# A change to a kernel

A Trainium2 kernel in Tile for eight cores. Each change is traced through the code before it is run; then its result is given, and at the end why.

## The inputs

From the reference program:

~~~python
D_MODEL = 1024
BATCH = 1
SEQ = 512
DEPTH = 2
N_A_LAYERS = DEPTH // 2
N_B_LAYERS = DEPTH - N_A_LAYERS
D_SSM = D_MODEL
SSM_GROUP = 16
N_GROUPS = D_SSM // SSM_GROUP
STATE = 64
N_HEADS = 16
HEAD_DIM = 64
D_ATT = N_HEADS * HEAD_DIM
D_FF = 2816
CONV_W = 3
Q_BLOCK = 128
EPS = 1e-6
DT_MIN = 1e-3
DT_MAX = 1e-1
kernel_name = "yoco_s5_stickbreaking_convffn"
_drawn_inputs = setup_float32
def setup_float32(seed: int = 0) -> dict:
    key = jax.random.key(0)
    ks = jax.random.split(key, 24)
    f32 = jnp.float32
    nrm = lambda k, shape, s: jax.random.normal(k, shape, f32) * s
    n_idx = jnp.arange(STATE, dtype=f32)
    return {
        "x": jax.random.normal(ks[0], (BATCH, SEQ, D_MODEL), f32),
        "norm_mix": 1.0 + nrm(ks[1], (DEPTH, D_MODEL), 0.02),
        "norm_ffn": 1.0 + nrm(ks[2], (DEPTH, D_MODEL), 0.02),
        "norm_kv": 1.0 + nrm(ks[3], (D_MODEL,), 0.02),
        "norm_final": 1.0 + nrm(ks[4], (D_MODEL,), 0.02),
        "ssm_w_in": nrm(ks[5], (N_A_LAYERS, D_MODEL, D_SSM), D_MODEL ** -0.5),
        "ssm_a_re": -0.5 * jnp.exp(nrm(ks[6], (N_A_LAYERS, N_GROUPS, STATE), 0.05)),
        "ssm_a_im": math.pi * n_idx + nrm(ks[7], (N_A_LAYERS, N_GROUPS, STATE), 0.01),
        "ssm_log_dt": jax.random.uniform(ks[8], (N_A_LAYERS, N_GROUPS), f32,
                                         minval=math.log(DT_MIN), maxval=math.log(DT_MAX)),
        "ssm_b_re": nrm(ks[9], (N_A_LAYERS, N_GROUPS, STATE, SSM_GROUP), (2 * SSM_GROUP) ** -0.5),
        "ssm_b_im": nrm(ks[10], (N_A_LAYERS, N_GROUPS, STATE, SSM_GROUP), (2 * SSM_GROUP) ** -0.5),
        "ssm_c_re": nrm(ks[11], (N_A_LAYERS, N_GROUPS, SSM_GROUP, STATE), (2 * STATE) ** -0.5),
        "ssm_c_im": nrm(ks[12], (N_A_LAYERS, N_GROUPS, SSM_GROUP, STATE), (2 * STATE) ** -0.5),
        "ssm_d": nrm(ks[13], (N_A_LAYERS, N_GROUPS, SSM_GROUP), 1.0),
        "ssm_w_glu": nrm(ks[14], (N_A_LAYERS, D_SSM, 2 * D_MODEL), D_SSM ** -0.5),
        "kv_w": nrm(ks[15], (D_MODEL, 2 * D_ATT), D_MODEL ** -0.5),
        "attn_w_q": nrm(ks[16], (N_B_LAYERS, D_MODEL, D_ATT), D_MODEL ** -0.5),
        "attn_w_o": nrm(ks[17], (N_B_LAYERS, D_ATT, D_MODEL), D_ATT ** -0.5),
        "ffn_w_up": nrm(ks[18], (DEPTH, D_MODEL, 2 * D_FF), D_MODEL ** -0.5),
        "ffn_conv_w": nrm(ks[19], (DEPTH, CONV_W, 1, D_FF), CONV_W ** -0.5),
        "ffn_conv_b": nrm(ks[20], (DEPTH, D_FF), 0.01),
        "ffn_w_down": nrm(ks[21], (DEPTH, D_FF, D_MODEL), D_FF ** -0.5),
    }
def setup_float32(seed=0):
    import zlib
    import numpy as np
    out = dict(_drawn_inputs(seed))
    spreads = {}
    factors = {'norm_mix': 5.397,
     'norm_ffn': 2.792,
     'norm_kv': 5.365,
     'norm_final': 2.871,
     'ssm_a_re': 8.0,
     'ssm_b_re': 3.203,
     'ssm_b_im': 3.168,
     'ssm_c_re': 3.215,
     'ssm_c_im': 3.161,
     'ffn_conv_b': 8.0}
    for name, (base, spread) in spreads.items():
        noise = np.random.default_rng([zlib.crc32(name.encode()), seed]).standard_normal(out[name].shape)
        drawn = base * np.exp(spread * noise) if base else spread * noise
        out[name] = __import__('jax').numpy.asarray(drawn.astype(out[name].dtype))
    for name, factor in factors.items():
        out[name] = (out[name] * factor).astype(out[name].dtype)
    return out
def setup_inputs():
    return {k: jnp.asarray(v).astype(jnp.bfloat16) for k, v in setup_float32(0).items()}
~~~

## The kernel

This version passes the check below. Parts that the changes do not touch are left out, as marked.

~~~python
import math
from contextlib import ExitStack
import numpy as np
import concourse.bass as bass
from concourse import mybir
G8 = [list(range(8))]
ACT = mybir.ActivationFunctionType
ALU = mybir.AluOpType
BF = mybir.dt.bfloat16
F32 = mybir.dt.float32
HF = mybir.dt.float16
AX8 = ("core_a", "core_b", "hbm")
TWO_PI = 6.2831845
MAGIC = 12582912.0
def input_shard_spec():
    return {
        "ssm_w_in": (None, None, AX8),
        "ssm_a_re": (None, AX8, None),
        "ssm_a_im": (None, AX8, None),
        "ssm_log_dt": (None, AX8),
        "ssm_b_re": (None, AX8, None, None),
        "ssm_b_im": (None, AX8, None, None),
        "ssm_c_re": (None, AX8, None, None),
        "ssm_c_im": (None, AX8, None, None),
        "ssm_d": (None, AX8, None),
        "attn_w_q": (None, None, AX8),
        "ffn_conv_w": (None, None, None, AX8),
        "ffn_conv_b": (None, AX8),
        "ffn_w_down": (None, AX8, None),
    }
def _consts():
    p = np.arange(128)
    ident = np.eye(128)
    bmask = (p[:, None] // 16 == p[None, :] // 16).astype(np.float32)
    tri = -(p[:, None] >= p[None, :]).astype(np.float32)
    ones = -np.ones((128, 128), np.float32)
    cm = (p[:, None] < p[None, :]).astype(np.float32)
    bm = np.where(cm > 0, 0.0, -60000.0)
    perm = np.zeros((128, 128))
    perm[p[:64] + 64, p[:64]] = 1
    perm[p[:64], p[:64] + 64] = -1
    tj = (p[:, None] == 32 * (p[None, :] % 4) + p[None, :] // 4).astype(np.float32)
    sel4 = (p[:, None] // 4 == p[None, :] // 4).astype(np.float32)
    b16 = np.concatenate([ident, bmask, perm, tri, ones, cm, bm, tj], 1)
    b16 = b16.astype(np.float16)
    sel32 = (p[:, None] % 32 == p[None, :] % 32).astype(np.float32)
    kv = np.tile(np.arange(9)[None, :], (128, 1))
    cv = np.tile((8 * np.arange(64))[None, :], (128, 1))
    sgn = np.where(p < 64, 1.0, -1.0)[:, None]
    even = ((p // 16) % 2 == 0).astype(np.float32)[:, None]
    hpi = np.full((128, 1), math.pi / 2)
    mhalf = np.full((128, 1), -0.5)
    f32 = np.concatenate([kv, cv, sgn, -sgn, even, 1 - even, hpi, mhalf, ident[:, 0:64], sel32, sel4], 1)
    return b16, f32.astype(np.float32)
def kernel(tc, ins, outs):
    nc = tc.nc
    out = outs[0]
    b16_np, f32_np = _consts()
    b16_d = nc.inline_tensor(b16_np, name="cst_b16")
    f32_d = nc.inline_tensor(f32_np, name="cst_f32")
    NF = f32_np.shape[1]
    pid = nc.sync.partition_id()
    with tc.sbuf_pool(name="sb", bufs=1) as sb:
        def T(shape, dt, name, tag=None, bufs=1):
            if tag is None:
                return sb.tile(shape, dt, name=name)
            return sb.tile(shape, dt, name=name, tag=tag, bufs=bufs)
        ET = mybir.EngineType
        cur = [None, None]
        stack = ExitStack()
        def scratch(name, engines=()):
            stack.close()
            if name:
                cur[0] = stack.enter_context(tc.sbuf_pool(name=name, bufs=1, reuse_waits="tile"))
                cur[1] = stack.enter_context(tc.psum_pool(name="p" + name, bufs=1, reuse_waits="tile"))
                stack.enter_context(tc.manual_schedule(engines=set(engines)))
        scratch("sc1", (ET.Pool, ET.SP, ET.PE, ET.DVE, ET.Activation))
        def S(shape, dt, name, tag=None, bufs=1):
            if tag is None:
                return cur[0].tile(shape, dt, name=name)
            return cur[0].tile(shape, dt, name=name, tag=tag, bufs=bufs)
        def PS(tag, shape=(128, 512), dt=F32, bufs=None):
            return cur[1].tile(list(shape), dt, name=tag, tag=tag, bufs=bufs or {"mm": 6, "acc": 2, "tr": 2, "b4": 1}[tag])
        V, A, P, TE, SY = nc.vector, nc.scalar, nc.gpsimd, nc.tensor, nc.sync
        cf = T([128, NF], F32, "cf")
        cb = T([128, 1024], HF, "cb")
        x0 = T([64, 1024], BF, "x0")
        ldt = T([128, 8], BF, "ldt")
        rowsA, rowsN, rowsB = T([16, 128], BF, "rowsA"), T([16, 128], BF, "rowsN"), T([8, 128], BF, "rowsB")
        bst = T([128, 2, 8, 16], BF, "bst")
        cnat = T([128, 192], BF, "cnat")
        win = T([128, 8, 128], BF, "win")
        dcol = T([128, 1], BF, "dcol")
        crow = T([8, 352], BF, "crow")
        wg = T([128, 8, 2, 128], BF, "wg")
        xtok, xT = T([128, 4, 128], BF, "xtok"), T([128, 512], BF, "xT")
        gcol, gcf = T([128, 1], BF, "gcol"), T([128, 1], F32, "gcf")
        wup = [T([128, 8, 2, 352], BF, f"wup{l}") for l in range(2)]
        wdn = [T([128, 3, 1024], BF, f"wdn{l}") for l in range(2)]
        wq = T([128, 8, 128], BF, "wq")
        wkv = T([128, 8, 2, 128], BF, "wkv")
        wo = T([128, 8, 1024], BF, "wo")
        gfin = T([128, 256], BF, "gfin")
        gnf = [T([128, 256], BF, f"gnf{l}") for l in range(2)]
        warm = T([128, 1], F32, "warm")
        V.memset(warm[:], 0.0)
        eps = T([128, 1], F32, "eps")
        V.memset(eps[:], 1e-6)
        onef = T([128, 1], F32, "onef")
        V.memset(onef[:], 1.0)
        CA = [S([128, 9, 4, 48], HF, f"CA{i}") for i in range(2)]
        mm_ = [S([128, 8, 64], HF, f"m{i}") for i in range(2)]
        rho = S([128, 8, 64], F32, "rho")
        V.memset(rho[:, :, 0:1], 0.0)
        for i in range(2):
            V.memset(CA[i][:, :, :, 16:32], 0.0)
            V.memset(mm_[i][:, :, 0:1], 0.0)
        A.dma_start(out=rowsA[0:8, :], in_=ins["ssm_a_re"][0].unsqueeze(1).to_broadcast([8, 2, 64]))
        A.dma_start(out=rowsA[8:16, :], in_=ins["ssm_a_im"][0].unsqueeze(1).to_broadcast([8, 2, 64]))
        A.dma_start(out=rowsN[:], in_=ins["norm_mix"].rearrange("l (k c) -> (l k) c", c=128))
        A.activation(warm[:], warm[:], ACT.Exp)
        P.dma_start(out=cb[:, 0:384], in_=b16_d[:, 0:384])
        P.dma_start(out=ldt[:], in_=ins["ssm_log_dt"][:, :].to_broadcast([128, 8]))
        for h in range(2):
            SY.dma_start(out=x0[32 * h:32 * h + 32, :], in_=ins["x"][0, bass.ds(pid * 32 + 256 * h, 32), :])
        P.dma_start(out=cf[:, 0:143], in_=f32_d[:, 0:143])
        bre = ins["ssm_b_re"][0].rearrange("g p h -> p g h")
        bim = ins["ssm_b_im"][0].rearrange("g p h -> p g h")
        P.dma_start(out=cnat[:, 0:64], in_=ins["ssm_c_re"][0].rearrange("g h p -> (g h) p"))
        P.dma_start(out=cnat[:, 64:128], in_=ins["ssm_c_im"][0].rearrange("g h p -> (g h) p"))
        bld = [(bst[0:64, 0], bre), (bst[64:128, 0], bim), (bst[0:64, 1], bim), (bst[64:128, 1], bre)]
        wsrc = ins["ssm_w_in"][0].rearrange("(k p) c -> p k c", p=128)
        for k in range(0, 8, 4):
            SY.dma_start(out=win[:, k:k + 4, :], in_=wsrc[:, k:k + 4, :])
            SY.dma_start(out=bld[k // 2][0], in_=bld[k // 2][1])
            SY.dma_start(out=bld[k // 2 + 1][0], in_=bld[k // 2 + 1][1])
        SY.dma_start(out=dcol[:], in_=ins["ssm_d"][0].rearrange("g h -> (g h)").unsqueeze(1))
        def after(d, gate):
            tc.add_manual_dep(d.ins, gate, mybir.DependencyInfo(mybir.DependencyClass.Sync, mybir.DependencyReason.DATA), reason="keeps the queue free for an exchange")
        def load_rest(gate):
            gsrc = ins["ssm_w_glu"][0].rearrange("(k p) c -> p k c", p=128)
            for v in (1, 0):
                for k in range(0, 8, 2):
                    d = SY.dma_start(out=wg[:, k:k + 2, v, :], in_=gsrc[:, k:k + 2, bass.ds(pid * 128 + 1024 * v, 128)])
                    if v and k == 0:
                        after(d, gate)
            SY.dma_start(out=xtok[:], in_=ins["x"][0].rearrange("(b p) c -> p b c", p=128)[:, :, bass.ds(pid * 128, 128)])
            def load_row(dst, src, eng=SY):
                for j in range(4):
                    eng.dma_start(out=dst[32 * j:32 * j + 32, :], in_=src[256 * j:256 * j + 256].unsqueeze(0).to_broadcast([32, 256]))
            def load_up(l, v, gate=None):
                src = ins["ffn_w_up"][l].rearrange("(k p) c -> p k c", p=128)
                for k, n in ((0, 2), (2, 1), (3, 2), (5, 1), (6, 2)):
                    d = SY.dma_start(out=wup[l][:, k:k + n, v, :], in_=src[:, k:k + n, bass.ds(pid * 352 + 2816 * v, 352)])
                    if gate is not None:
                        after(d, gate)
                        gate = None
            def load_down(l, gate=None):
                for i in range(3):
                    n = 128 if i < 2 else 96
                    for c in range(0, 1024, 512):
                        d = SY.dma_start(out=wdn[l][0:n, i, c:c + 512], in_=ins["ffn_w_down"][l, 128 * i:128 * i + n, c:c + 512])
                        if gate is not None:
                            after(d, gate)
                            gate = None
            load_up(0, 0)
            load_up(0, 1)
            SY.dma_start(out=gcol[:], in_=ins["norm_ffn"][0, bass.ds(pid * 128, 128)].unsqueeze(1))
            SY.dma_start(out=rowsB[0:8, :], in_=ins["norm_kv"].rearrange("(k c) -> k c", c=128))
            SY.dma_start(out=crow[0:6, :], in_=ins["ffn_conv_w"].rearrange("l t o c -> (l t o) c"))
            SY.dma_start(out=crow[6:8, :], in_=ins["ffn_conv_b"][:, :])
            def load_q(gate):
                kvs = ins["kv_w"].rearrange("(k p) c -> p k c", p=128)
                qsrc = ins["attn_w_q"][0].rearrange("(k p) c -> p k c", p=128)
                for k in range(0, 8, 2):
                    d = SY.dma_start(out=wq[:, k:k + 2, :], in_=qsrc[:, k:k + 2, :])
                    if k == 0:
                        after(d, gate)
                    SY.dma_start(out=wkv[:, k:k + 2, 0, :], in_=kvs[:, k:k + 2, bass.ds(pid * 128, 128)])
                    SY.dma_start(out=wkv[:, k:k + 2, 1, :], in_=kvs[:, k:k + 2, bass.ds(pid * 128 + 1024, 128)])
                SY.dma_start(out=cb[:, 384:1024], in_=b16_d[:, 384:1024])
                load_o(0, 5)
            def load_o(k0, k1, gate=None):
                for k in range(k0, k1):
                    for c in range(0, 1024, 512):
                        d = SY.dma_start(out=wo[:, k, c:c + 512], in_=ins["attn_w_o"][0, 128 * k:128 * k + 128, c:c + 512])
                        if gate is not None:
                            after(d, gate)
                            gate = None
            return load_row, load_up, load_down, load_q, load_o
        ident, bmask, perm, tri, mones, cmask, bneg, tjp = (cb[:, 128 * i:128 * i + 128] for i in range(8))
        kvec, cvec, sel32, sel4 = cf[:, 0:9], cf[:, 9:73], cf[:, 143:271], cf[:, 271:399]
        sgn, nsgn, mev, mod_, hpi, mhalf = (cf[:, 73 + i:74 + i] for i in range(6))
        def allgather(src, name, n, tag=None, dt=HF, stream=None):
            dst = S([128, 8, n], dt, name, tag, 3)
            with tc.collective(replica_groups=G8, shared_outs=[dst[:]], sems=1, stream=stream) as cc:
                inc = cc.remote_dma_broadcast_einops(dst[:], src, remote_sem=cc.sems[0], repeat="R p f -> S p R f")
                cc.wait_inc(cc.sems[0], inc, acquire=[dst[:]])
            return dst
        def alltoall(src, shape, pattern, name, sizes=None, tag=None, stream=None):
            dst = S(shape, HF, name, tag, 1)
            with tc.collective(replica_groups=G8, shared_outs=[dst[:]], sems=1, stream=stream) as cc:
                inc = cc.remote_dma_broadcast_einops(dst[:], src, remote_sem=cc.sems[0], rearrange=pattern, sizes=sizes)
                cc.wait_inc(cc.sems[0], inc, acquire=[dst[:]])
            return dst
        R, RN = T([128, 16], F32, "R"), T([128, 16], F32, "RN")
        pt = PS("tr")
        TE.matmul(pt[:, 0:16], rowsA[:, :], ident[0:16, 0:16], start=True, stop=True)
        V.tensor_copy(R[:], pt[:, 0:16])
        are, aim = R[:, 0:8], R[:, 8:16]
        g_nm0, g_nm1 = RN[:, 0:8], RN[:, 8:16]
        R2 = T([128, 8], F32, "R2")
        g_kv = R2[:, 0:8]
        cwt = T([128, 3, 8], F32, "cwt")
        def late_rows():
            pt = PS("tr")
            TE.matmul(pt[:, 0:8], rowsB[:, :], ident[0:8, 0:8], start=True, stop=True)
            V.tensor_copy(R2[:], pt[:, 0:8])
            pt = PS("tr")
            for i in range(3):
                n = 128 if i < 2 else 96
                TE.matmul(pt[0:n, 8 * i:8 * i + 8], crow[:, 128 * i:128 * i + n], ident[0:8, 0:8], start=True, stop=True, skip_group_check=True)
            V.tensor_copy(cwt[:, 0:2, :], pt[:, 0:16].rearrange("p (a b) -> p a b", a=2))
            V.tensor_copy(cwt[0:96, 2, :], pt[0:96, 16:24])
        def heat(n, tag="tr"):
            wt = PS(tag)
            for _ in range(n):
                TE.matmul(wt[:, 0:384], ident, cb[:, 0:384], start=True, stop=True)
# ... lines 229 to 251 left out
        def cos_sin(ang, shape, name, dt=F32):
            cs = S([shape[0], 2] + shape[1:], dt, "cs" + name)
            ab = S(shape, F32, "ab" + name)
            A.activation(cs[:, 1], ang[:], ACT.Sin, scale=TWO_PI)
            A.activation(ab[:], ang[:], ACT.Abs)
            A.activation(cs[:, 0], ab[:], ACT.Sin, scale=-TWO_PI, bias=hpi)
            return cs
        csk = cos_sin(angk, shk, "k")
        pt = PS("tr")
        for b in range(8):
            TE.matmul(pt[:, 64 * b:64 * b + 64], x0[:, 128 * b:128 * b + 128], ident[0:64, 0:64], start=True, stop=True, skip_group_check=True)
        heat(5, "acc")
        h0T = [T([128, 8, 32], HF, f"h0T{h}") for h in range(2)]
        h0g = [S([128, 8, 256], HF, f"h0g{h}") for h in range(2)]
        rb0, rc0 = S([128, 8, 64], HF, "rb0"), S([128, 64], HF, "rc0")
        for h in range(2):
            V.tensor_tensor(h0T[h][:], pt[:, 0:512].rearrange("p (b h t) -> p h b t", b=8, h=2)[:, h],
                            g_nm0.unsqueeze(2).to_broadcast([128, 8, 32]), ALU.mult)
        V.tensor_copy(cnat[:, 128:192], cnat[:, 0:64])
# ... lines 271 to 314 left out
        XY = S([128, 2, 8, 16], HF, "XY")
        V.tensor_tensor(XY[:, 0], m1[:, 0], m2[:, 1], ALU.add)
        V.tensor_tensor(XY[:, 1], m1[:, 1], m2[:, 0], ALU.subtract)
        def ks(a, k):
            return a.unsqueeze(1).to_broadcast([128, k, 8, 16])
        def kg(v, k):
            return ARh[:, v, 0:k, :].unsqueeze(3).to_broadcast([128, k, 8, 16])
# ... lines 322 to 330 left out
        def umm(h):
            upp[h] = PS("acc")
            h0v = h0g[h][:].rearrange("p r (k t) -> p k r t", k=8)
            for k in range(8):
                TE.matmul(upp[h][:, 0:256].rearrange("p (r t) -> p r t", r=8), win[:, k, :], h0v[:, k], start=(k == 0), stop=(k == 7), skip_group_check=True)
        def us_norm(h):
            V.tensor_tensor(us[:, :, 32 * h:32 * h + 32].rearrange("p r (R c) -> p r R c", R=8),
                            upp[h][:, 0:256].rearrange("p (R c r) -> p r R c", R=8, r=8),
                            rb0[:, :, 32 * h:32 * h + 32].rearrange("p R (c r) -> p r R c", r=8), ALU.mult)
# ... lines 340 to 345 left out
        def xtr():
            px = PS("tr")
            for b in range(4):
                TE.matmul(px[:, 128 * b:128 * b + 128], xtok[:, b, :], ident, start=True, stop=True, skip_group_check=True)
            A.copy(xT[:], px[:])
        W = S([128, 8, 192], HF, "W")
# ... lines 352 to 363 left out
        def heatb(n):
            for _ in range(n):
                TE.matmul(pB[:, 3, 256:512], ident, cb[:, 0:256], start=True, stop=True, skip_group_check=True)
# ... lines 367 to 377 left out
        Kd, Kj = S([128, 128], HF, "Kd"), S([128, 8, 2, 16], HF, "Kj")
        dcf = S([128, 1], F32, "dcf")
        P.tensor_copy(dcf[:], dcol[:])
        P.tensor_scalar(Kd[:], ident, dcf[:], None, op0=ALU.mult)
        yp = PS("acc")
        def heaty(n):
            for _ in range(n):
                TE.matmul(yp[:, 0:256], ident, cb[:, 0:256], start=True, stop=True, skip_group_check=True)
        heaty(4)
        pk = PS("tr")
        pkv = pk[:, 0:256].rearrange("p (j e h) -> p j e h", j=8, e=2)
        for gp in range(4):
            TE.matmul(pkv[32 * gp:32 * gp + 32], XY[:, 0, 2 * gp:2 * gp + 2, :].rearrange("p g h -> p (g h)"),
                      CA[0][:, 0:8, gp, :].rearrange("p k (e h) -> p k e h", e=3)[:, :, 0:3:2, :], start=True, stop=True, skip_group_check=True)
        for e, mk in enumerate((mev, mod_)):
            A.mul(Kj[:, :, e, :], pkv[:, :, e, :], mk)
        P.dma_start(out=cf[:, 143:399], in_=f32_d[:, 143:399])
        for kk in range(0, 9, 3):
            px = PS("tr", (128, 3, 4, 2, 16))
            for e in range(2):
                TE.matmul(px[:, :, :, e, :], perm, CA[0][:, kk:kk + 3, :, 32 * e:32 * e + 16], start=(e == 0), stop=True, skip_group_check=True)
            heaty(1)
            o = CA[1][:, kk:kk + 3, :, :]
            for e in range(2):
                A.copy(o[:, :, :, 32 * e:32 * e + 16], px[:, :, :, e, :])
        heaty(1)
        ypv = yp[:].rearrange("p (r c) -> p r c", r=8)
        TE.matmul(ypv[:], Kd[:], us[:], start=True, stop=False, skip_group_check=True)
        for j in range(8):
            for gp in range(4):
                g = slice(32 * gp, 32 * gp + 32)
                TE.matmul(ypv[g, j:8, :], Kj[g, j].rearrange("p e h -> p (e h)"), us[g, 0:8 - j, :], start=False, stop=False, skip_group_check=True)
        gl = T([128, 1], F32, "gl")
        A.activation(gl[:], warm[:], ACT.Gelu_apprx_tanh)
        Bt, Bu, St = (S([128, 8, 64], HF, n) for n in ("Bt", "Bu", "St"))
        pv = pB[:, :, 0:256].rearrange("p g (v e c) -> p v g e c", e=2, v=2)
        for t, v, tb in ((Bt, 0, cosT), (Bu, 1, sinT)):
            V.tensor_tensor(t[:].rearrange("p (g e) c -> p g e c", e=2), pv[:, v], tb.rearrange("p (g e) c -> p g e c", e=2), ALU.mult)
        V.tensor_tensor(Bt[:], Bt[:], Bu[:], ALU.add)
        V.tensor_tensor_scan(St[:].rearrange("p g c -> p (g c)"), rho[:].rearrange("p g c -> p (g c)"),
                             Bt[:].rearrange("p g c -> p (g c)"), 0.0, ALU.mult, ALU.add)
        for i, tb in enumerate((cosT, sinT)):
            V.tensor_tensor(mm_[i][:, :, 1:64], tb[:, :, 0:63], St[:, :, 0:63], ALU.mult)
        for i in range(2):
            for r in range(8):
                for e in range(2):
                    for gp in range(4):
                        TE.matmul(ypv[32 * gp:32 * gp + 32, r, :], CA[i][:, r + 1, gp, 16 * e:16 * e + 32],
                                  mm_[i][:, 2 * gp + e, :], start=False, stop=(i == 1 and e == 1), skip_group_check=True)
        ysb = [T([128, 256], HF, f"ysb{h}") for h in range(2)]
        yg = [T([128, 8, 256], HF, f"yg{h}") for h in range(2)]
        with tc.collective(replica_groups=G8, shared_outs=[y[:] for y in yg], sems=2, stream=1) as cc:
            incs = []
            for h in range(2):
                gate = A.activation(ysb[h][:].rearrange("p (c r) -> p c r", r=8), yp[:].rearrange("p (r h c) -> p h c r", r=8, h=2)[:, h], ACT.Gelu_apprx_tanh)
                incs.append(cc.remote_dma_broadcast_einops(yg[h][:], ysb[h][:], remote_sem=cc.sems[h], repeat="R p f -> S p R f"))
            for h in range(2):
                cc.wait_inc(cc.sems[h], incs[h], acquire=[yg[h][:]])
        xtr()
        scratch("sc2", (ET.Pool, ET.SP, ET.PE, ET.DVE, ET.Activation))
        xs, xps = [None, None], [None, None]
        wqs, wks, wvs = (T([128, 8, 128], HF, n) for n in ("wqs", "wks", "wvs"))
        def fold():
            P.tensor_scalar(g_nm1, g_nm1, 0.125, None, op0=ALU.mult)
            P.tensor_tensor(wqs[:], wq[:], g_nm1.unsqueeze(2).to_broadcast([128, 8, 128]), ALU.mult)
            P.tensor_tensor(wks[:], wkv[:, :, 0, :], g_kv.unsqueeze(2).to_broadcast([128, 8, 128]), ALU.mult)
        def foldv(k0, k1, eng=None):
            if eng is not None:
                eng.tensor_tensor(wvs[:, k0:k1], wkv[:, k0:k1, 1, :], g_kv[:, k0:k1].unsqueeze(2).to_broadcast([128, k1 - k0, 128]), ALU.mult)
                return
            for k in range(k0, k1):
                A.mul(wvs[:, k, :], wkv[:, k, 1, :], g_kv[:, k:k + 1])
        def rowpack(lhs, w, base, pz, c0):
            for k in range(8):
                for j in range(4):
                    TE.matmul(pz[32 * j:32 * j + 32, c0:c0 + 256], lhs(k), w[:, k, base + 256 * j:base + 256 * j + 256],
                              start=False, stop=(k == 7), skip_group_check=True)
        gz, sqs, hbs, hv, rss, nts, rbs, gates = {}, {}, {}, {}, {}, {}, {}, {}
        hkf, xas, sls, xgs = {}, {}, {}, {}
        def glu(h):
            for v in (1, 0):
                gz[h, v] = PS("mm")
                for k in range(8):
                    TE.matmul(gz[h, v][:, 0:256], wg[:, k, v, :], yg[h][:, k, :], start=(k == 0), stop=(k == 7), skip_group_check=True)
        def glu2(h):
            sg = T([128, 256], F32, f"sg{h}")
            A.activation(sg[:], gz[h, 1][:, 0:256], ACT.Tanh, scale=0.5)
            V.scalar_tensor_tensor(sg[:], sg[:], 1.0, gz[h, 0][:, 0:256], op0=ALU.add, op1=ALU.mult)
            xa = T([128, 256], HF, f"xa{h}")
            V.scalar_tensor_tensor(xa[:], sg[:], gcf[:], xTg[:, 256 * h:256 * h + 256], op0=ALU.mult, op1=ALU.add)
            x1 = T([128, 256], HF, f"x1{h}")
            V.scalar_tensor_tensor(x1[:], sg[:], 0.5, xT[:, 256 * h:256 * h + 256], op0=ALU.mult, op1=ALU.add)
            xas[h] = x1, xa
        def asend(h, mid=None):
            x1, xa = xas[h]
            ga, sl = S([128, 8, 256], HF, f"ga{h}", "gx", 3), S([128, 8, 2], F32, f"sl{h}")
            xgs[h] = xg = T([128, 8, 32], HF, f"xg{h}")
            ssl = S([128, 2], F32, f"ssl{h}")
            with tc.collective(replica_groups=G8, shared_outs=[ga[:], sl[:], xg[:]], sems=3, stream=h) as cc:
                i0 = cc.remote_dma_broadcast_einops(ga[:], xa[:], remote_sem=cc.sems[0], repeat="R p f -> S p R f")
                sqx = S([128, 256], F32, f"sqx{h}", "sqx", 1)
                A.activation(sqx[:], x1[:], ACT.Square)
                if mid is not None:
                    mid()
                pt = PS("tr")
                for b in range(2):
                    TE.matmul(pt[:, b:b + 1], sqx[:, 128 * b:128 * b + 128], onef[:], start=True, stop=True, skip_group_check=True)
                V.tensor_copy(ssl[:], pt[:, 0:2])
                i1 = cc.remote_dma_broadcast_einops(sl[:], ssl[:], remote_sem=cc.sems[1], repeat="R p f -> S p R f")
                i2 = cc.remote_dma_broadcast_einops(xg[:], x1[:].rearrange("p (s t) -> p s t", s=8), remote_sem=cc.sems[2], rearrange="R p S f -> S p R f")
                cc.wait_inc(cc.sems[0], i0, acquire=[ga[:]])
                cc.wait_inc(cc.sems[1], i1, acquire=[sl[:]])
                cc.wait_inc(cc.sems[2], i2, acquire=[xg[:]])
            sls[h] = sl
            hkf[h] = lambda k: ga[:, k, :].rearrange("p (r t) -> p r t", r=8)
        ars = {}
        def ars1(h):
            ar = S([128, 4], F32, f"ar{h}")
            rh = S([128, 2], HF, f"arh{h}")
            V.tensor_reduce(ar[:, 0:2], sls[h][:].rearrange("p r b -> p b r"), mybir.AxisListType.X, ALU.add)
            V.tensor_scalar(ar[:, 0:2], ar[:, 0:2], 1.0 / 1024, 1e-6, op0=ALU.mult, op1=ALU.add)
            P.tensor_tensor(rh[:], ar[:, 0:2], mhalf.to_broadcast([128, 2]), ALU.pow)
            ars[h] = rh
        def ars2(h):
            pr = PS("tr")
            for b in range(2):
                TE.matmul(pr[:, 128 * b:128 * b + 128], ars[h][:, b:b + 1].to_broadcast([128, 128]), ident, start=True, stop=True, skip_group_check=True)
            rb = S([128, 256], HF, f"rba{h}")
            gates["rb", h] = A.copy(rb[:], pr[:, 0:256])
            rbs[h] = rb[:]
        def res(h, sm, l, m):
            if l:
                TE.matmul(sm[:, 0:256], m, xs[h][:], start=True, stop=False, skip_group_check=True)
                return
            for r in range(8):
                TE.matmul(sm[32 * (r // 2):32 * (r // 2) + 32, 128 * (r % 2):128 * (r % 2) + 128], xgs[h][:, r, :], ident,
                          start=(r % 2 == 0), stop=False, skip_group_check=True)
        def nsq(h, name):
            junk = S([128, 256], HF, "junk" + name, "junk", 2)
            ss = T([128, 1], F32, "ss" + name)
            d = A.activation(junk[:], xps[h][:, 0:256], ACT.Square, accum_out=ss[:])
            if name[0] in "cd":
                after(d, gates["xh" + name].ins.name)
            sqs[h] = ss
        def nsqv(h, name):
            junk = S([128, 256], F32, "jv" + name, "jv", 1)
            sqs[h] = ss = T([128, 1], F32, "ss" + name)
            V.tensor_tensor_reduce(junk[:], hbs[h][:], hbs[h][:], 1.0, 0.0, ALU.mult, ALU.add, ss[:])
        xts = {}
        def ncast(h, name, gain=None):
            xh = T([128, 256], HF, "xh" + name)
            if gain is None:
                gates["xh" + name] = V.tensor_copy(xh[:], xps[h][:, 0:256])
                xs[h] = xh
            else:
                gates["xh" + name] = V.tensor_tensor(xh[:], xps[h][:, 0:256], gain[:], ALU.mult)
            hbs[h] = xh
        def ntr(h):
            pt = PS("tr", (128, 1024), HF)
            for b in range(2):
                TE.transpose(pt[:, 128 * b:128 * b + 128], hbs[h][:, 128 * b:128 * b + 128], ident)
            xts[h] = T([128, 256], HF, f"xt{h}", f"xt{h}", 2)
            A.copy(xts[h][:], pt[:, 0:256])
        def nsel(h, name, n=32):
            pt = PS("tr")
            TE.matmul(pt[:, 0:1], sel32, sqs[h][:], start=True, stop=True)
            nt = T([128, 2], F32, "nt" + name)
            V.tensor_scalar(nt[:, 0:1], pt[:, 0:1], 1.0 / 1024, 1e-6, op0=ALU.mult, op1=ALU.add)
            nts[h] = nt
        def npow(h):
            P.tensor_tensor(nts[h][:, 1:2], nts[h][:, 0:1], mhalf, ALU.pow)
            rss[h] = nts[h][:, 1:2]
        def nsend(h, name, mid=None):
            g, rb = S([128, 8, 256], HF, "g" + name, "gx", 3), S([128, 8, 32], HF, "rb" + name, "rb", 3)
            rc = S([128, 32], HF, "rc" + name, "rc", 2)
            with tc.collective(replica_groups=G8, shared_outs=[g[:], rb[:]], sems=2, stream=h) as cc:
                i0 = cc.remote_dma_broadcast_einops(g[:], xts[h][:], remote_sem=cc.sems[0], repeat="R p f -> S p R f")
                npow(h)
                gv = g[:].rearrange("p r (b j t) -> p r j b t", b=2, j=4)
                hkf[h] = lambda k: gv[:, :, k // 2, k % 2, :]
                rbs[h] = rb[:].rearrange("p r t -> p (r t)")
                if mid is not None:
                    mid()
                pr = PS("tr")
                TE.matmul(pr[:, 0:32], rss[h][0:32].to_broadcast([32, 128]), sel32[0:32, 0:32], start=True, stop=True)
                gates["rc" + name] = V.tensor_copy(rc[:], pr[:, 0:32])
                i1 = cc.remote_dma_broadcast_einops(rb[:], rc[:], remote_sem=cc.sems[1], repeat="R p f -> S p R f")
                cc.wait_inc(cc.sems[0], i0, acquire=[g[:]])
                cc.wait_inc(cc.sems[1], i1, acquire=[rb[:]])
        def hk(h, k):
            return hkf[h](k)
        gprev = [None] * 3
        acts, parts, rvs, sms = {}, {}, {}, {}
        gus, acs, gss = {}, {}, {}
        def table(func):
            return A.activation(gl[:], warm[:], func)
        def upmm(l, h, i, v):
            n = 128 if i < 2 else 96
            gus[l, h, i, v] = PS("mm")
            for k in range(8):
                TE.matmul(gus[l, h, i, v][0:n, 0:256].rearrange("p (r t) -> p r t", r=8),
                          wup[l][:, k, v, 128 * i:128 * i + n], hk(h, k),
                          start=(k == 0), stop=(k == 7), skip_group_check=True)
        def upe(l, h, i):
            n = 128 if i < 2 else 96
            gs = S([128, 258], F32, f"gs{l}{h}{i}", "gs", 6)
            if h == 0:
                V.memset(gs[0:n, 0:2], 0.0)
            else:
                V.tensor_copy(gs[0:n, 0:2], gss[l, 0, i][0:n, 256:258])
            V.tensor_tensor(gs[0:n, 2:258], gus[l, h, i, 0][0:n, 0:256], rbs[h][0:n], ALU.mult)
            gss[l, h, i] = gs
        def upg(l, h, i):
            upmm(l, h, i, 0)
            upe(l, h, i)
        def upc1(l, h, i):
            n = 128 if i < 2 else 96
            acs[l, h, i] = ac = S([128, 256], F32, f"ac{l}{h}{i}", "ac", 4)
            A.activation(ac[0:n], gss[l, h, i][0:n, 2:258], ACT.Identity, scale=cwt[0:n, i, 3 * l + 2:3 * l + 3], bias=cwt[0:n, i, 6 + l:7 + l])
        def upv2(l, h, i):
            n = 128 if i < 2 else 96
            gs, ac = gss[l, h, i], acs[l, h, i]
            for tap in (1, 0):
                V.scalar_tensor_tensor(ac[0:n], gs[0:n, tap:tap + 256], cwt[0:n, i, 3 * l + tap:3 * l + tap + 1], ac[0:n], op0=ALU.mult, op1=ALU.add)
        urs = {}
        def upu(l, h, i):
            if (l, h, i) in urs:
                return
            n = 128 if i < 2 else 96
            u = S([128, 256], F32, f"ur{l}{h}{i}", "ur", 3)[0:n, :]
            if l == 0 and (h == 0 or i == 0) or i == 2:
                V.tensor_tensor(u, gus[l, h, i, 1][0:n, 0:256], rbs[h][0:n], ALU.mult)
            else:
                A.copy(u, gus[l, h, i, 1][0:n, 0:256])
                P.tensor_tensor(u, u, rbs[h][0:n], ALU.mult)
            urs[l, h, i] = u
        def ups(l, h, i):
            n = 128 if i < 2 else 96
            if (l, h, i, 1) in gus and not (l == 0 and (h == 0 or i == 0) or i == 2):
                upu(l, h, i)
            A.activation(acs[l, h, i][0:n], acs[l, h, i][0:n], ACT.Silu)
        def upc2(l, h, i):
            upv2(l, h, i)
            ups(l, h, i)
        def upc(l, h, i):
            upc1(l, h, i)
            upc2(l, h, i)
        def upm(l, h, i):
            n = 128 if i < 2 else 96
            at = S([128, 256], HF, f"at{l}{h}{i}", "at", 6)
            upu(l, h, i)
            u = urs[l, h, i]
            gates[l, h, i] = V.tensor_tensor(at[0:n].rearrange("p (a s t) -> p s a t", a=2, s=8),
                            acs[l, h, i][0:n].rearrange("p (s a t) -> p s a t", s=8, a=2),
                            u.rearrange("p (s a t) -> p s a t", s=8, a=2), ALU.mult)
            acts[l, h, i] = at
        def up(l, h, i):
            upg(l, h, i)
            upmm(l, h, i, 1)
            upc(l, h, i)
            upm(l, h, i)
        pds = {}
        def dmm(l, h, c, a, i):
            n = 128 if i < 2 else 96
            TE.matmul(pds[l, h, c, a][:], acts[l, h, i][0:n, 128 * a:128 * a + 128],
                      wdn[l][0:n, i, 512 * c:512 * c + 512], start=(i == 0), stop=(i == 2), skip_group_check=True)
        def dms(l, h, c, a, i):
            n = 128 if i < 2 else 96
            TE.matmul(pds[l, h, c, a][:].rearrange("p (j c) -> p j c", j=4), acts[l, h, i][0:n, 128 * a:128 * a + 128],
                      wdn[l][0:n, i, :].rearrange("p (j s c) -> p s j c", j=4, s=2)[:, c], start=(i == 0), stop=(i == 2), skip_group_check=True)
        def down1(l, h, c0=None):
            for c in range(2) if c0 is None else (c0,):
                for a in range(2):
                    pds[l, h, c, a] = PS("mm")
                    for i in range(2):
                        dms(l, h, c, a, i)
        def downs(l, h, stream=1):
            dst = [S([128, 8, 128], HF, f"rv{l}{h}{c}", f"rvs{c}", 1) for c in range(2)]
            rvs[l, h] = dst
            own = [S([128, 4, 2, 128], HF, f"pt{l}{h}{c}", f"pt{c}", 1) for c in range(2)]
            with tc.collective(replica_groups=G8, shared_outs=[d[:] for d in dst], sems=2, stream=stream) as cc:
                incs = []
# ... lines 660 to 668 left out
        def summs(l, h, early=None):
            m = tjp if l else ident
            xps[h] = sm = PS("mm")
            res(h, sm, l, m)
            if early is not None:
                early()
            for c in range(2):
                for r in range(8):
                    TE.matmul(sm[:, 128 * c:128 * c + 128], m, rvs[l, h][c][:, r, :], start=False, stop=(r == 7), skip_group_check=True)
        def down2(l, h, c, own=None):
            if own is not None:
                part = own[:].rearrange("p (j a) c -> p j a c", a=2)
            else:
                if c == 0:
                    parts[l, h] = S([128, 4, 2, 256], HF, f"part{l}{h}", "part", 2)
                part = parts[l, h][:, 2 * c:2 * c + 2]
            for a in range(2):
                dmm(l, h, c, a, 2)
                eng = V.tensor_copy if a else A.copy
                eng(part[:, :, a, :], pds[l, h, c, a][:].rearrange("p (j c) -> p j c", j=2))
        def down(l, h, c):
            for a in range(2):
                pds[l, h, c, a] = PS("mm")
                for i in range(2):
                    dmm(l, h, c, a, i)
            down2(l, h, c)
        def send(l, h):
            rvs[l, h] = alltoall(parts[l, h][:].rearrange("p j a c -> p (j a c)"), [128, 8, 256], "R (S t) (q c) -> S (q t) R c",
                                 f"rv{l}{h}", sizes={"q": 8, "t": 16}, tag="rv", stream=h)
        def summ(l, h):
            xps[h] = sm = PS("mm")
            res(h, sm, l, ident)
            for r in range(8):
                TE.matmul(sm[:, 0:256], ident, rvs[l, h][:, r, :], start=False, stop=(r == 7), skip_group_check=True)
# ... lines 703 to 705 left out
        def proj(h, w, pz, c0):
            for k in range(8):
                TE.matmul(pz[:, c0:c0 + 256].rearrange("p (r t) -> p r t", r=8), w[:, k, :], hk(h, k),
                          start=(k == 0), stop=(k == 7), skip_group_check=True)
        def qproj(h):
            qp = PS("mm")
            proj(h, wqs, qp, 0)
            qTs[h] = T([128, 256], HF, f"qT{h}")
            V.tensor_tensor(qTs[h][:], qp[:, 0:256], rbs[h], ALU.mult)
        def kproj(h):
            kp = PS("mm")
            proj(h, wks, kp, 0)
            V.tensor_tensor(kT[:, 256 * h:256 * h + 256], kp[:, 0:256], rbs[h], ALU.mult)
        def vproj(h):
            vp = PS("mm")
            proj(h, wvs, vp, 0)
            vps[h] = vp
        vps = {}
        def vev(h):
            vTs[h] = T([128, 256], HF, f"vT{h}")
            V.tensor_tensor(vTs[h][:], vps[h][:, 0:256], rbs[h], ALU.mult)
        def vtr(h):
            if h == 0:
                vev(h)
            pt = PS("tr", (128, 1024), HF)
            for a in range(2):
                TE.transpose(pt[:, 128 * a:128 * a + 128], vTs[h][:, 128 * a:128 * a + 128], ident)
            V.tensor_copy(vv[:, 2 * h:2 * h + 2, :], pt[:, 0:256].rearrange("p (a c) -> p a c", a=2))
        def diag2(ap):
            return ap.rearrange("p (b c) -> p b c", c=128)[:, 0::2, :]
        def score(h, n, q):
# ... lines 737 to 743 left out
            TE.matmul(z[:, 0:256], kk[:, s0:s0 + 128], qq, start=True, stop=True, skip_group_check=True)
            TE.matmul(z[:, 256:wd], kk[:, s0 + 128:s0 + 256], qq[:, 128:256] if dg else qq, start=False, stop=True, skip_group_check=True)
            nm = f"{h}{n}{q}"
            L = S([128, 512], HF, "L" + nm, "L", 6)
            A.activation(L[:, 0:wd], z[:, 0:wd], ACT.Softplus)
            Ls[h, n, q] = L
        def maskL(h, n):
            L = Ls[h, n, h]
            if True:
                V.scalar_tensor_tensor(diag2(L[:, 0:384]), diag2(L[:, 0:384]), 60000.0, cmask.unsqueeze(1).to_broadcast([128, 2, 128]), op0=ALU.min, op1=ALU.mult)
        def weigh(h, n, q):
            z, L = zs[h, n, q], Ls[h, n, q]
            dg = q == h
            wd = 384 if dg else 512
            def acc(o, w, r):
                TE.matmul(o, w, r, start=False, stop=True, skip_group_check=True)
            if dg:
                acc(diag2(z[:, 0:384]), ident, bneg.unsqueeze(1).to_broadcast([128, 2, 128]))
            acc(z[:, 0:wd], tri, L[:, 0:wd])
            if dg:
                acc(z[:, 128:256], mones, L[:, 256:384])
            else:
                acc(z[:, 0:256], mones, L[:, 256:512])
                L1 = Ls[h, n, 1]
                acc(z[:].rearrange("p (e t) -> p e t", e=2), mones, L1[:, 0:256].unsqueeze(1).to_broadcast([128, 2, 256]))
                acc(z[:].rearrange("p (e t) -> p e t", e=2)[:, :, 128:256], mones, L1[:, 256:384].unsqueeze(1).to_broadcast([128, 2, 128]))
            w = S([128, 512], HF, f"w{h}{n}{q}", "w", 4)
            gates["w", h, n, q] = A.activation(w[:, 0:wd], z[:, 0:wd], ACT.Exp)
            return w
        def apply(h, n, q, w, first, last):
            if (h, 0) not in ops:
                ops[h, 0] = PS("tr")
            o = ops[h, 0][64 * n:64 * n + 64, :]
            vn = vv[:, :, 64 * n:64 * n + 64]
            TE.matmul(o[:, 0:256], vn[:, 2 * q, :], w[:, 0:256], start=first, stop=False, skip_group_check=True)
            if q == h:
                TE.matmul(o[:, 128:256], vn[:, 2 * q + 1, :], w[:, 256:384], start=False, stop=last, skip_group_check=True)
            else:
                TE.matmul(o[:, 0:256], vn[:, 2 * q + 1, :], w[:, 256:512], start=False, stop=last, skip_group_check=True)
        def osend(h):
            ob = T([128, 8, 32], HF, f"ob{h}")
            V.tensor_copy(ob[:], ops[h, 0][:, 0:256].rearrange("p (s t) -> p s t", s=8))
            obs[h] = alltoall(ob[:], [128, 8, 32], "R p S f -> S p R f", f"og{h}", stream=h)
        def oproj(h):
            xps[h] = wp = PS("mm")
            TE.matmul(wp[:, 0:256], ident, xs[h][:], start=True, stop=False, skip_group_check=True)
            rowpack(lambda k: obs[h][:, k, :], wo, 0, wp, 0)
        def x3(h):
            xs[h] = T([128, 256], HF, f"x3{h}")
            A.copy(xs[h][:], xps[h][:, 0:256])
        fin = {}
        def nfin(h):
            pt = PS("tr")
            TE.matmul(pt[:, 0:1], sel4, sqs[h][:], start=True, stop=True)
            nt = T([128, 2], F32, f"ntd{h}")
            if h:
                A.activation(nt[:, 0:1], pt[:, 0:1], ACT.Sqrt, scale=1.0 / 1024, bias=eps[:])
                V.reciprocal(nt[:, 1:2], nt[:, 0:1])
            else:
                V.tensor_scalar(nt[:, 0:1], pt[:, 0:1], 1.0 / 1024, 1e-6, op0=ALU.mult, op1=ALU.add)
                P.tensor_tensor(nt[:, 1:2], nt[:, 0:1], mhalf, ALU.pow)
            rss[h] = nt[:, 1:2]
        def fsend(h, mid=None):
            fy = S([128, 256], HF, f"fy{h}")
            gates["xhd%d" % h] = V.tensor_tensor(fy[:], xps[h][:, 0:256], gfin[:], ALU.mult)
            nsq(h, "d%d" % h)
            gy, gr = S([128, 8, 256], HF, f"fg{h}", "gx", 3), S([128, 8], F32, f"fr{h}")
            with tc.collective(replica_groups=G8, shared_outs=[gy[:], gr[:]], sems=2, stream=h) as cc:
                i0 = cc.remote_dma_broadcast_einops(gy[:], fy[:], remote_sem=cc.sems[0], repeat="R p f -> S p R f")
                if mid is not None:
                    mid()
                else:
                    nfin(h)
                i1 = cc.remote_dma_broadcast_einops(gr[:].unsqueeze(2), rss[h], remote_sem=cc.sems[1], repeat="R p f -> S p R f")
                cc.wait_inc(cc.sems[0], i0, acquire=[gy[:]])
                cc.wait_inc(cc.sems[1], i1, acquire=[gr[:]])
            fin[h] = gy, gr
        def finish(h):
            gy, gr = fin[h]
            fo = S([128, 8, 256], BF, f"fo{h}")
            dst = out[0, 256 * h:256 * h + 256, :].rearrange("(r t) (j c) -> (t j) r c", r=8, j=4)
            def mul(r):
                if r < 6:
                    V.tensor_scalar(fo[:, r], gy[:, r], gr[:, r:r + 1], None, op0=ALU.mult)
                else:
                    A.mul(fo[:, r], gy[:, r], gr[:, r:r + 1])
            for r in (0, 1, 6, 7, 2, 3, 4, 5):
                mul(r)
                if r % 2:
                    (A if r == 7 else SY).dma_start(out=dst[:, r - 1:r + 1], in_=fo[:, r - 1:r + 1])
        after(table(ACT.Silu), gate.ins.name)
        load_down(0, gate.ins.name)
        heat(9)
        glu(0)
        glu(1)
        xTg = T([128, 512], HF, "xTg")
        after(V.tensor_copy(gcf[:], gcol[:]), gate.ins.name)
        V.tensor_scalar(xTg[:], xT[:], gcf[:], None, op0=ALU.mult)
        V.tensor_scalar(gcf[:], gcf[:], 0.5, None, op0=ALU.mult)
        glu2(0)
        late_rows()
        def fa(l, h, i):
            upmm(l, h, i, 0)
            upe(l, h, i)
            upc1(l, h, i)
        def fb(l, h, i):
            upv2(l, h, i)
            ups(l, h, i)
        asend(0)
        glu2(1)
        upmm(0, 0, 0, 0)
        asend(1, lambda: ars1(0))
        ars2(0)
        load_q(gates["rb", 0].ins.name)
        upmm(0, 0, 0, 1)
        upe(0, 0, 0)
        upc1(0, 0, 0)
        ars1(1)
        fold()
        fb(0, 0, 0)
        fa(0, 0, 1)
        upm(0, 0, 0)
        upmm(0, 0, 1, 1)
        ars2(1)
        fb(0, 0, 1)
        fa(0, 0, 2)
        upm(0, 0, 1)
        upmm(0, 0, 2, 1)
        fb(0, 0, 2)
        fa(0, 1, 0)
        upm(0, 0, 2)
        upmm(0, 1, 0, 1)
        down(0, 0, 0)
        down(0, 0, 1)
        send(0, 0)
        foldv(0, 4)
        foldv(4, 8, P)
        fb(0, 1, 0)
        fa(0, 1, 1)
        upm(0, 1, 0)
        load_o(5, 8, gates[0, 1, 0].ins.name)
        upmm(0, 1, 1, 1)
        fb(0, 1, 1)
        fa(0, 1, 2)
        summ(0, 0)
        ncast(0, "b0", None)
        upm(0, 1, 1)
        nsq(0, "b0")
        upmm(0, 1, 2, 1)
        upv2(0, 1, 2)
        ntr(0)
        nsel(0, "b0")
        def mid():
            down1(0, 1)
            ups(0, 1, 2)
            table(ACT.Softplus)
            upm(0, 1, 2)
        nsend(0, "b0", mid)
        downs(0, 1)
        qproj(0)
        kproj(0)
        summs(0, 1)
        ncast(1, "b1", None)
        load_up(1, 0, gates["xhb1"].ins.name)
        load_row(gnf[1], ins["norm_ffn"][1])
        nsqv(1, "b1")
        score(0, 0, 0)
        score(0, 1, 0)
        ntr(1)
        table(ACT.Exp)
        vproj(0)
        maskL(0, 0)
        maskL(0, 1)
        nsel(1, "b1")
        w = {}
        def mid():
            w[0] = weigh(0, 0, 0)
            w[1] = weigh(0, 1, 0)
            table(ACT.Softplus)
            vtr(0)
        nsend(1, "b1", mid)
        w0, w1 = w[0], w[1]
        heat(3)
        apply(0, 0, 0, w0, True, True)
        apply(0, 1, 0, w1, True, True)
        osend(0)
        qproj(1)
        kproj(1)
        oproj(0)
        ncast(0, "c0", gnf[1])
        nsq(0, "c0")
        load_up(1, 1, gates["xhc0"].ins.name)
        vproj(1)
        ntr(0)
        nsel(0, "c0")
        vev(1)
        score(1, 0, 1)
        score(1, 1, 1)
        w = {}
        def mid():
            score(1, 0, 0)
            score(1, 1, 0)
            x3(0)
            table(ACT.Exp)
            maskL(1, 0)
            maskL(1, 1)
            vtr(1)
            w[0, 1] = weigh(1, 0, 1)
            w[1, 1] = weigh(1, 1, 1)
        nsend(0, "c0", mid)
        load_down(1, gates["w", 1, 0, 1].ins.name)
# ... lines 955 to 977 left out
        def mid():
            fb(1, 0, 1)
            fa(1, 0, 2)
            upmm(1, 0, 2, 1)
            upm(1, 0, 1)
# ... lines 983 to 998 left out
        def mid():
            down1(1, 1, 0)
            fb(1, 1, 2)
            nfin(0)
            down1(1, 1, 1)
            upm(1, 1, 2)
# ... lines 1005 to 1013 left out
~~~

## The check

Each version is built for the chip and then run in the instruction-level simulator with its race detector on. The run must end, and the outputs must be finite and agree with the reference within bounds. A version can fail by a data race, a semaphore race, a deadlock, NaN or inf, wrong values, a read of memory that it has not written, or a refusal by the build. The simulator fills memory that was never written with NaN and refuses most reads of bytes that still belong to an earlier tile. Tile gives a tile its slot at its first write; tiles of one tag take their slots in the order in which the code first writes them, while other ready work may be reordered; a deadlock over slots is found when the kernel is built. The race detector takes semaphore waits and drains, with what follows from them, as order. Queue order serves between TensorE's matmuls and transposes, except in the row-tile case below; on another engine it does not order a compute instruction's write after an earlier compute instruction's read, whatever the distance. It also counts as data races, when nothing orders them, two engines on one PSUM bank and 32-partition quadrant, reads included; two matmuls from different row tiles of one tiling mode into one bank and quadrant; and two Pool instructions in which different Q7 cores both read or both write the same 16 partitions, the cores being counted from each operand's start partition. A wait on an engine's compute instruction covers its earlier compute instructions. Most reads of SBUF or PSUM bytes last written under another tensor's name are refused, padding included.

## Change 1, to the kernel above

~~~diff
--- before.py
+++ after.py
@@ -106,7 +106,7 @@
         V.memset(warm[:], 0.0)
         eps = T([128, 1], F32, "eps")
         V.memset(eps[:], 1e-6)
-        onef = T([128, 1], F32, "onef")
+        onef = T([128, 1], BF, "onef")
         V.memset(onef[:], 1.0)
         CA = [S([128, 9, 4, 48], HF, f"CA{i}") for i in range(2)]
         mm_ = [S([128, 8, 64], HF, f"m{i}") for i in range(2)]
@@ -475,7 +475,7 @@
             ssl = S([128, 2], F32, f"ssl{h}")
             with tc.collective(replica_groups=G8, shared_outs=[ga[:], sl[:], xg[:]], sems=3, stream=h) as cc:
                 i0 = cc.remote_dma_broadcast_einops(ga[:], xa[:], remote_sem=cc.sems[0], repeat="R p f -> S p R f")
-                sqx = S([128, 256], F32, f"sqx{h}", "sqx", 1)
+                sqx = S([128, 256], BF, f"sqx{h}", "sqx", 1)
                 A.activation(sqx[:], x1[:], ACT.Square)
                 if mid is not None:
                     mid()
@@ -841,7 +841,6 @@
         V.tensor_scalar(xTg[:], xT[:], gcf[:], None, op0=ALU.mult)
         V.tensor_scalar(gcf[:], gcf[:], 0.5, None, op0=ALU.mult)
         glu2(0)
-        late_rows()
         def fa(l, h, i):
             upmm(l, h, i, 0)
             upe(l, h, i)
@@ -851,6 +850,7 @@
             ups(l, h, i)
         asend(0)
         glu2(1)
+        late_rows()
         upmm(0, 0, 0, 0)
         asend(1, lambda: ars1(0))
         ars2(0)
~~~

### Trace

1. The diff, hunk by hunk.
   - `onef` goes from F32 to BF: [128, 1], pool `sb`, written by `V.memset(onef[:], 1.0)`.
   - `sqx{h}` goes from F32 to BF: [128, 256], pool sc2, tag "sqx", one slot; written by ScalarE, read by TensorE.
   - `late_rows()` moves from after `glu2(0)` to after `asend(0)` and `glu2(1)`, before `upmm(0, 0, 0, 0)`. It touches two "tr" PSUM tiles, `R2` (`g_kv`), `cwt`, `rowsB`, `crow`.

2. Operand legality of the BF pair. The only printed reader is `TE.matmul(pt[:, b:b + 1], sqx[:, 128 * b:128 * b + 128], onef[:], ...)`. Stationary is BF [128, 128], moving is BF [128, 1], output F32 in PSUM. Both operands change together, so no F32 operand meets a 16-bit one. Elsewhere the kernel mixes BF with HF, as in `rowsA` against `ident`, so 16-bit operands are ordinary here. Is `onef` read elsewhere as F32, say as a bias? Printed lines show none; the left-out lines 229 to 251 and others cannot be checked. A memset of 1.0 into BF is exact. Its byte size is 2 in a padded tile, so space does not grow.

3. Does a low-precision accumulation check apply? `A.activation(sqx[:], x1[:], ACT.Square)` has no `accum_out`, so BF is merely an output dtype. The sum over 128 partitions occurs in PSUM in fp32, and `ssl` is F32. No reduction is written in BF.

4. Precision. A square rounded to BF has relative error at most 2^-9, about 0.002, with near-random sign. Summed over 1024 channels the relative error of the mean is about 0.001/sqrt(1024) times a small factor, below 1e-4. Then `ars1` takes power -0.5, halving it, and stores it in HF `rh`, whose own rounding is up to 2^-11. The added error lies below that. BF has fp32's exponent range, so no overflow appears. Values are safe.

5. The "sqx" slot. Bufs is 1: `sqx0` first written in `asend(0)`, read by two matmuls; `sqx1` written in `asend(1)`, waiting on the release of `sqx0`. The order of first writes is unchanged, and size is equal for both. That wait is the same as before.

6. Who reads what `late_rows` writes? `cwt` is first read in `upc1(0, 0, 0)`: `scale=cwt[0:n, i, 3 * l + 2:3 * l + 3]`. In the new order `late_rows()` precedes `upmm(0, 0, 0, 0)`, `asend(1, ...)`, `ars2(0)`, and only then `upc1(0, 0, 0)`. `g_kv` is first read in `fold()`, later still. Between the old and new places stand `asend(0)` and `glu2(1)`. `asend(0)` uses `xas`, `onef`, "tr"; `glu2(1)` uses `gz`, `gcf`, `xTg`, `xT`. Neither reads `R2` or `cwt`. No read overtakes its write.

7. The "tr" ring, two slots. sc2 order before: `heat(9)`, late_rows pt1, pt2, asend(0) pt, asend(1) pt, ars2(0) pr. After: heat, asend(0) pt, pt1, pt2, asend(1) pt, ars2(0) pr. Slots run 0, 1, 0, 1, 0, 1. Could a manual-order engine wait on itself? pt1 needs heat's slot, whose tile has only TensorE accesses. pt2 needs asend(0)'s pt released by `V.tensor_copy(ssl[:], pt[:, 0:2])`, issued before `glu2(1)` on VectorE. asend(1)'s pt needs pt1 released by `V.tensor_copy(R2[:], ...)`. ars2's pr needs pt2 released by the two `cwt` copies, all VectorE instructions already issued ahead. No cycle forms.

8. Queue order on VectorE: glu2(1)'s three operations now precede the `R2` copy. They need `gz[1, v]` and Tanh, both earlier on their queues. TensorE then runs late_rows' matmuls, which need `rowsB` and `crow`. Those loads sit on SP, issued by `load_rest`, whose call is in left-out lines. Do they depend on asend(0)? `load_rest(gate)` is placed before `load_q`, whose gate is `gates["rb", 0]`, much later. The gate of `load_down(0, gate.ins.name)` is an earlier Gelu. No dependence runs back to late_rows.

9. Does the collective wait block? `cc.wait_inc(..., acquire=[ga[:]])` in `asend(0)` closes before `glu2(1)` in the code. If some engine waits there, the peers' sends come from their own asend(0), which precedes late_rows on every core; nothing in it needs `cwt` or `R2`. In fact asend(0)'s TensorE part now no longer waits on the two row loads.

10. PSUM contents. pt2 writes rows 0:96 for i = 2, and the copy reads `pt[0:96, 16:24]`; the first copy reads columns 0 to 15 on 128 partitions, all written. `start=True` in one bank clears bits, not data, as the Trainium skill's PSUM page says, and each matmul is single. asend(0)'s two columns follow the same rule. The tile framework orders the VectorE reads against TensorE writes.

11. Weighing. The riskiest new access is the `cwt` read in `upc1(0, 0, 0)`, closed by `late_rows()` standing ahead of `upmm(0, 0, 0, 0)`; the precision loss is closed by F32 PSUM sums and the HF `rh`. The hidden readers of `onef` are the residue of doubt. The forecast is that the version passes.

Verdict before the run: it passes the check (chance of passing: 91 in 100).

### Result

The version passed the check.

## Why change 1 passed

A near version read memory that it had not written, or went out of bounds:

~~~text
concourse.bass_interp.WorkerFailure: Worker process crashed during simulation: 1 (exit code 1), 2 (exit code 1), 3 (exit code 1), 4 (exit code 1), 6 (exit code 1), 7 (exit code 1), 8 (exit code 1)
Worker 1 raised RuntimeError: Attempt to read data for sbuf tensor cb_108 (id: 7) accessed memory that's uninitialized
(The other workers' errors are in this exception's `raised`, and on stderr.)
~~~

From that version to this one:

~~~diff
--- before.py
+++ after.py
@@ -107,5 +107,5 @@
         eps = T([128, 1], F32, "eps")
         V.memset(eps[:], 1e-6)
-        onef = T([128, 1], F32, "onef")
+        onef = T([128, 1], BF, "onef")
         V.memset(onef[:], 1.0)
         CA = [S([128, 9, 4, 48], HF, f"CA{i}") for i in range(2)]
@@ -482,5 +482,5 @@
                 pt = PS("tr")
                 for b in range(2):
-                    TE.matmul(pt[:, b:b + 1], sqx[:, 128 * b:128 * b + 128], mones[:, 0:1], start=True, stop=True, skip_group_check=True)
+                    TE.matmul(pt[:, b:b + 1], sqx[:, 128 * b:128 * b + 128], onef[:], start=True, stop=True, skip_group_check=True)
                 V.tensor_copy(ssl[:], pt[:, 0:2])
                 i1 = cc.remote_dma_broadcast_einops(sl[:], ssl[:], remote_sem=cc.sems[1], repeat="R p f -> S p R f")
~~~

The sensitive place is the moving operand of `TE.matmul(pt[:, b:b + 1], sqx[:, 128 * b:128 * b + 128], onef[:], ...)` in `asend`. Once `sqx` is BF, that operand is narrowed too, and it must hold ones before `asend(0)` runs. `onef` does: `V.memset(onef[:], 1.0)` stands near the top of the kernel.

The near version took `mones[:, 0:1]` instead. By the unpacking of `cb` into eight 128-column pieces, `mones` is `cb[:, 512:640]`. The early load fills only `cb[:, 0:384]`. The printed load of `cb[:, 384:1024]` sits in `load_q`, which is called after `asend(0)`, `asend(1, ...)` and `ars2(0)`. So the read met unwritten bytes, as "sbuf tensor cb_108 ... uninitialized" says. The message does not name the reader, but this matmul's operand is the only read of `cb` in the lines that differ, and the version without it passed. `mones` also holds -1, so the sums would have had the wrong sign (not run).

The deciding rule comes from the check and the message: bytes must be written before they are read. The rest holds because squares are still summed in F32 PSUM, and `late_rows()` still precedes the first `cwt` read in `upc1(0, 0, 0)`.

On a chip. No chip run of this version is shown, and a pass in the simulator leaves that open.

The trace in hindsight. The forecast was right. Step 2 came nearest, noting that both operands change together and that the memset gives an exact 1.0; it never asked whether the ones are written before `asend(0)`, the point on which the near version fell. Step 6 closed the moved call.

Step 4 is false: "at most 2^-9, about 0.002". BF keeps 8 significant bits, so rounding to nearest errs by up to 2^-8, about 0.004; the conclusion survives. Step 9 is false: "the two row loads". `late_rows` needs three: `rowsB`, `crow[0:6]`, `crow[6:8]`. Its question whether an engine waits is settled: `cc.wait_inc` itself holds none; accesses to the acquired buffers wait.

Steps 2 and 8 rested partly on left-out lines; the pass settles their doubts for the simulator.

To carry over. When a matmul's constant operand is narrowed or replaced, find the write of exactly those columns and check that it comes before the first read: here `cb` is loaded in two pieces, the second only in `load_q`.
